# A change to a kernel

A Trainium2 kernel in raw Bass. Each change is traced through the code before it is run; then its result is given, and at the end why.

## The inputs

From the reference program:

~~~python
D_MODEL = 1024
BATCH = 1
SEQ = 512
DEPTH = 1
CHUNK = 64
D_MIX = D_MODEL
GM_GROUPS = 8
GM_GROUP_DIM = 64
GM_WIDTH = GM_GROUPS * GM_GROUP_DIM
GM_BLOCK = 128
DN_HEADS = 4
DN_HEAD_DIM = 128
DN_WIDTH = DN_HEADS * DN_HEAD_DIM
DN_CONV = 4
D_IN = 2 * GM_WIDTH + 4 * DN_WIDTH + 2 * DN_HEADS
D_FF = 2816
EPS = 1e-6
N_META = 16
BLOCK = 128
PAD = BLOCK - N_META
HEAD_DIM = 64
SB_HEADS = 8
SB_WIDTH = SB_HEADS * HEAD_DIM
SWA_Q_HEADS = 16
SWA_KV_HEADS = 2
SWA_GROUP = SWA_Q_HEADS // SWA_KV_HEADS
SWA_WIDTH = SWA_Q_HEADS * HEAD_DIM
SWA_KV_WIDTH = SWA_KV_HEADS * HEAD_DIM
WINDOW = 128
ROPE_THETA = 10000.0
RMS_EPS = 1e-6
SPLITS = (SB_WIDTH, SB_WIDTH, SB_WIDTH, SWA_WIDTH, SWA_KV_WIDTH, SWA_KV_WIDTH, SB_WIDTH, SWA_WIDTH, D_MODEL, D_MODEL)
IN_COLS = sum(SPLITS)
_drawn_inputs = setup_inputs
def setup_inputs(seed=0):
    out = dict(first_inputs(seed))
    for name, value in second_inputs(seed + 1).items():
        if name != "x":
            out[name + "_2"] = value
    return out
def setup_inputs(seed=0):
    import zlib
    import numpy as np
    out = dict(_drawn_inputs(seed))
    spreads = {}
    factors = {'gm_ln_g': 3.445,
     'gm_ln_b': 8.0,
     'dn_norm': 3.304,
     'ffn2_norm': 3.352,
     'norm_gain_2': 8.0,
     'attn_sinks_2': 8.0,
     'final_norm_gain_2': 2.702}
    for name, (base, spread) in spreads.items():
        noise = np.random.default_rng([zlib.crc32(name.encode()), seed]).standard_normal(out[name].shape)
        drawn = base * np.exp(spread * noise) if base else spread * noise
        out[name] = __import__('jax').numpy.asarray(drawn.astype(out[name].dtype))
    for name, factor in factors.items():
        out[name] = (out[name] * factor).astype(out[name].dtype)
    return out
~~~

## The kernel

This version passes the check below. Parts that the changes do not touch are left out, as marked.

~~~python
from contextlib import ExitStack
import numpy as np
import concourse.bass as bass
from concourse import mybir
P = 128
F32 = mybir.dt.float32
F32R = mybir.dt.float32r
ALU = mybir.AluOpType
ACT = mybir.ActivationFunctionType
AX_X = mybir.AxisListType.X
T = 512
D = 1024
KD = D // P
# ... lines 14 to 18 left out
META = 16
TM = META + T
CH = 64
NC = T // CH
H = 4
LEVELS = 6
GG = 8
HD = 64
NEG = -1e30
V_FFN1, V_MIX, V_FFN2, V_FIN1, V_N2, V_DN, V_CONV = 0, 8, 16, 24, 32, 40, 41
# ... lines 29 to 31 left out
N_MIX = N_FFN1 + 3 * FP
MIX_SLABS = (4, 5, 6, 7, 8, 9, 2, 3, 0, 1, 10, 11)
N_OUT1 = N_MIX + len(MIX_SLABS)
N_FFN2 = N_OUT1 + 4
# ... lines 36 to 40 left out
def constants():
# ... lines 42 to 44 left out
    ones = np.ones((P, P))
    base = [np.eye(P), ones, np.full((P, 8), 1e-6)]
    neg = lambda keep: np.where(keep, 0.0, NEG)
    mix = [same & (i <= j), same, (i // CH == 0) * ones, (i // CH == 1) * ones, neg(same & (i <= j)), neg(same & (j < i))]
# ... lines 49 to 51 left out
    att = [np.ones((P, 384)), j < i, neg(j < i), prev, own, (np.arange(T)[None, :] % META != META - 1) * np.ones((P, T))]
    half = HD // 2
    rot = np.zeros((P, P))
    for m in range(P):
        if m % HD < half:
# ... lines 57 to 60 left out
    for g in range(2):
        dup = np.zeros((P, P))
        for m in range(P):
            dup[g * HD + m % HD, m] = 1.0
# ... lines 65 to 70 left out
def program(nc, a, out):
    with ExitStack() as ctx:
        sem = lambda name: ctx.enter_context(nc.semaphore(name))
        cursor = [(nc.sbuf_base + 31) // 32 * 32]
        def sb(name, shape, dt=F32):
            t = nc.alloc_sbuf_tensor_at(name, shape, dt, offset=cursor[0])
            cursor[0] += (4 * int(np.prod(shape[1:])) + 31) // 32 * 32
            return t
# ... lines 79 to 85 left out
        ident, ones, epsc = base_c[:, 0:P], base_c[:, P:2 * P], base_c[:, 2 * P:2 * P + 1]
        rows_at = cursor[0]
        rows = sb("rows", [P, P])
        cols = sb("cols", [P, P])
# ... lines 90 to 94 left out
        sq = sb("sq", [P, 2, T])
        smalls_at = cursor[0]
        sumsq = sb("sumsq", [P, TM])
        gs = sb("gs", [P, 2, T])
# ... lines 99 to 101 left out
        sums2 = gs[:, 0]
# ... lines 103 to 128 left out
        vb = sb("vb", [P, H, T])
        kb_at = cursor[0]
        kb = sb("kb", [P, H, T])
        kd = sb("kd", [P, H, T])
        Z = sb("Z", [P, H, T])
# ... lines 134 to 140 left out
        zT = sb("zT", [P, 4, T])
# ... lines 142 to 163 left out
        yh = lambda k: ya_hi[:, k] if k < 4 else yb_hi[:, k - 4]
        yl = lambda k: ya_lo0[:] if k < 1 else ya_lo1[:, k - 1] if k < 4 else yb_lo[:, k - 4]
# ... lines 166 to 175 left out
        Qs = sb("Qs", [P, 4, T])
        Ks = sb("Ks", [P, 4, TM])
        Vs = sb("Vs", [P, TT, T])
        Vm = sb("Vm", [META, T])
        zs = sb("zs", [P, 12, T])
        qw_at = cursor[0]
        Qw = sb("Qw", [P, 8, T])
        Kw = sb("Kw", [P, 2, TM])
        Vw = sb("Vw", [P, TT, P])
        Vwm = sb("Vwm", [META, P])
        attm = sb("attm", [P, 1408])
        scan_mask, neg_diag, win_mask, meta_mask = attm[:, 0:512], attm[:, 512:640], attm[:, 640:896], attm[:, 896:1408]
        work_at = cursor[0]
        ropec = sb("ropec", [P, 5 * P + 2 * TM])
        rot_q = ropec[:, 0:P]
        dup_k = [ropec[:, (1 + 2 * g) * P:(2 + 2 * g) * P] for g in range(2)]
        rot_k = [ropec[:, (2 + 2 * g) * P:(3 + 2 * g) * P] for g in range(2)]
        cosT, sinT = ropec[:, 5 * P:5 * P + TM], ropec[:, 5 * P + TM:]
        kraw = sb("kraw", [P, TM])
        cursor[0] = work_at
        wT = sb("wT", [P, 2, T])
        argm = sb("argm", [P, T])
        ctok = sb("ctok", [P, 32])
        kblk = sb("kblk", [P, 4, 2 * META])
        wm = sb("wm", [P, 2, HD])
        wTm = sb("wTm", [META, T])
        assert cursor[0] <= nc.sbuf_usable_end
        cursor[0] = region
        g_lowt = sb("g_lowt", [P, 12, T])
        ost_at = region
        cursor[0] = qw_at
        g_hight = sb("g_hight", [P, 4, T])
        asb_hi = sb("asb_hi", [P, 4, T], F32R)
        asb_lo = sb("asb_lo", [P, 4, T], F32R)
        mg_lo = sb("mg_lo", [P, KD, T], F32R)
# ... lines 211 to 217 left out
        banks = [ctx.enter_context(nc.psum_tensor(f"bank{i}", [P, 512], F32)) for i in range(8)]
# ... lines 219 to 227 left out
        hi_done, split_done = sem("hi_done"), sem("split_done")
        eighths = sem("eighths")
        xT_mm, x_ready, cols_ready = sem("xT_mm"), sem("x_ready"), sem("cols_ready")
# ... lines 231 to 251 left out
        vn_mm, vn_done, su_mm, s_done, o_mm, f_ev, ya_mul = (
            sem(s) for s in ("vn_mm", "vn_done", "su_mm", "s_done", "o_mm", "f_ev", "ya_mul"))
        ob_done, ob_sq, ob_mm, ob_rn, ob_nrm, yb_done, y_hi, y_lo = (
            sem(s) for s in ("ob_done", "ob_sq", "ob_mm", "ob_rn", "ob_nrm", "yb_done", "y_hi", "y_lo"))
# ... lines 256 to 266 left out
        vw_mm, vg_done, kb_done = sem("vw_mm"), sem("vg_done"), sem("kb_done")
        pq_ev, pt_ev, th_done = sem("pq_ev"), sem("pt_ev"), sem("th_done")
# ... lines 269 to 271 left out
        def gain(q, d):
            at = (V_FFN1, V_MIX, V_FFN2, V_FG2)[q] + d
            return cols[:, at:at + 1]
# ... lines 275 to 278 left out
        vwf = gs[:].rearrange("p a b -> p (a b)")[:, 0:TM]
        w3 = lambda u: (gs[:, 0], gs[:, 1], hf[:, 0])[u % 3]
        block = ctx.enter_context(nc.Block())
        @block.sync
        def _(sp):
            def load(n, src, slot=None):
                slot = n % 2 if slot is None else slot
                if not isinstance(n, int) or n >= 2:
                    sp.wait_ge(split_done, n - 1)
# ... lines 288 to 329 left out
            columns(N_OUT1, a["w_out"][0], range(4))
# ... lines 331 to 349 left out
        def _(pool):
            parts = pool.alloc_register("high_parts")
            def split(n, slot, loads):
# ... lines 353 to 361 left out
                nc.gpsimd.tensor_tensor(w_lo[:, slot], raw[:, slot], w_hi[:, slot].bitcast(F32), ALU.subtract).then_inc(split_done, 1)
            pool.wait_ge(split_done, 1)
# ... lines 364 to 373 left out
            for h in range(H):
                e = (sq, hf)[h % 2]
# ... lines 376 to 379 left out
                nc.gpsimd.tensor_tensor(quarters(e[:, 0]), quarters(gs[:, 0]), over4(neg_incl), ALU.add).then_inc(arg_done, 1)
                nc.gpsimd.tensor_tensor(quarters(e[:, 1]), over4(neg_strict), quarters(gs[:, 0]), ALU.subtract).then_inc(arg_done, 1)
# ... lines 382 to 387 left out
            for t in range(TT):
                nc.gpsimd.tensor_scalar(vtok[:, t], vtok[:, t], mv[:, t, 0:1], rln[:, t:t + 1], ALU.subtract, ALU.mult).then_inc(ln_app, 1)
# ... lines 390 to 397 left out
        def _(act):
            A = nc.scalar.activation
            def high(q, d):
                act.wait_ge(x_ready, 8 * q + d + 1)
                nc.scalar.mul(xn_hi[:, d, META:TM], xT[:, d], gain(q, d)).then_inc(xhi_done, 1)
            def square(q, d):
                if 8 * q + d >= 2:
                    act.wait_ge(acc_done, 8 * q + d - 1)
                A(sq[:, d % 2], xT[:, d], ACT.Square).then_inc(sq_done, 1)
# ... lines 407 to 417 left out
            def ffn(base):
                def pair(i, guard):
                    for f in range(2):
                        act.wait_ge(f_gate, base + 2 * i + f + 1)
                        A(gs[:, f], gs[:, f], ACT.Silu).then_inc(f_silu, 1)
                    for f in range(2):
                        act.wait_ge(f_mul, base + 2 * i + f + 1)
                        dst = h_hi[:, bass.ds(2 * i + f, 1), :] if guard else h_hi[:, f:f + 1, :]
                        nc.scalar.copy(dst.rearrange("p a t -> p (a t)"), hf[:, f]).then_inc(f_hi, 1)
                pair(0, False)
                if base == 0:
                    act.wait_ge(meta_dve, 2)
                    nc.scalar.copy(xn_hi[:, :, 0:META], meta_f[:]).then_inc(meta_act, 1)
# ... lines 431 to 434 left out
            nc.scalar.copy(w_hi[:, 0], raw[:, 0]).then_inc(hi_done, 1)
            for name, r, n in (("mix_norm", V_MIX, 8), ("ffn2_norm", V_FFN2, 8), ("norm_gain_2", V_N2, 8), ("dn_norm", V_DN, 1)):
# ... lines 437 to 459 left out
            nc.scalar.copy(wba_hi[:, 0:KD * 8], wba[:].rearrange("p k c -> p (k c)")).then_inc(ba_split, 1)
            act.preload_act_table(ACT.Silu)
            for j in range(12):
                if j == 8:
# ... lines 464 to 480 left out
                    def l2_root(i):
# ... lines 482 to 484 left out
                        A(gs[:, i % 2], banks[4 + i % 2][:], ACT.Ln, bias=epsc).then_inc(l2rn, 1)
                        act.wait_ge(l2rn, 2 * i + 1)
                        A(gs[:, i % 2], gs[:, i % 2], ACT.Exp, scale=-0.5).then_inc(l2rn, 1)
                    for i in range(9):
                        if i < 8:
# ... lines 490 to 492 left out
                            A(sq[:, i % 2], qkv[:, i], ACT.Square).then_inc(l2sq, 1)
# ... lines 494 to 499 left out
            def gate_ev(j):
                t = j % 4
                act.wait_ge(eighths, 8 * (N_MIX + 6) + 4 * (j // 2) + 4)
                nc.scalar.mul(vtok[:, t, (j // 4) * SC:(j // 4 + 1) * SC], banks[(7, 0, 1, 7)[j // 2]][:, (j % 2) * SC:(j % 2 + 1) * SC],
                              rtok[:, t:t + 1]).then_inc(va_done, 1)
            for h in range(H):
# ... lines 506 to 511 left out
                nc.scalar.copy(gs[:, 0], banks[2][:]).then_inc(rs_done, 1)
# ... lines 513 to 515 left out
                A(gs[:, 1], gs[:, 0], ACT.Exp).then_inc(er_done, 1)
                for part, bias in ((0, s_ngc), (1, s_c[:, 0])):
                    act.wait_ge(arg_done, 2 * h + part + 1)
                    for p in range(4):
                        e = (sq, hf)[h % 2][:, part, p * P:(p + 1) * P]
                        A(e, e, ACT.Exp,
                          bias=bias[:, 4 * h + p:4 * h + p + 1]).then_inc(exp_done, 1)
                for j in ((0, 1), (2, 3), (), (4, 5, 6, 7))[h]:
                    gate_ev(j)
# ... lines 525 to 527 left out
            for g in range(2):
# ... lines 529 to 533 left out
                for level in range(1, LEVELS):
                    for hh in range(2):
# ... lines 536 to 539 left out
                        nc.scalar.copy(Pp[:, hh], banks[hh][:]).then_inc(pp_copy, 1)
            for h in range(H):
                act.wait_ge(nw_mm, h + 1)
                nc.scalar.mul(kb[:, h], banks[6 + h % 2][:], -1.0).then_inc(nw_done, 1)
            for c in range(NC):
                if c >= 4:
                    act.wait_ge(ya_mul, 4)
                    nc.scalar.copy(yh(c - 4), ya[:, c - 4]).then_inc(y_hi, 1)
                act.wait_ge(fz_ev, c + 1)
                if c < 4:
                    A(gs[:, c % 2], gs[:, c % 2], ACT.Gelu_apprx_tanh).then_inc(f_ev, 1)
# ... lines 551 to 577 stand in the diff
            root(3)
            act.wait_ge(r4_st, 2)
            A(gs[:, 1], gs[:, 1], ACT.Ln, bias=epsc, scale=1.0 / D).then_inc(r4_ln, 1)
            act.wait_ge(r4_ln, 1)
            A(gs[:, 1], gs[:, 1], ACT.Exp, scale=-0.5).then_inc(r4_ln, 1)
            act.wait_ge(rt_done, 2)
            for s in range(2):
                for t in range(TT):
                    if t % 2 == 0:
                        act.wait_ge(eighths, 8 * (N_P2 + 4 + s) + 2 * t + 4)
                    nc.scalar.mul(Vs[:, t, s * SC:(s + 1) * SC], banks[4 + t // 2][:, SC * (t % 2):SC * (t % 2) + SC], rtok[:, t:t + 1]).then_inc(pt_ev, 1)
                nc.scalar.copy(Vm[:, s * SC:(s + 1) * SC], banks[6][0:META, 0:SC]).then_inc(pt_ev, 1)
            act.wait_ge(vw_mm, 2)
            nc.scalar.copy(Vw[:].rearrange("p a b -> p (a b)"), banks[4][:]).then_inc(pt_ev, 1)
            nc.scalar.copy(Vwm[:], banks[6][0:META, 0:P]).then_inc(pt_ev, 1)
            act.preload_act_table_set("natural_log_exp_and_others")
            act.wait_ge(zm_mm, 1)
            A(sq[:, 0], banks[2][:], ACT.Abs).then_inc(am_st, 1)
            act.wait_ge(am_st, 1)
            A(sq[:, 0], sq[:, 0], ACT.Exp, scale=-1.0).then_inc(am_st, 1)
            act.wait_ge(am_st, 2)
            A(sq[:, 0], sq[:, 0], ACT.Ln, bias=1.0).then_inc(am_st, 1)
            act.wait_ge(gm_st, 1)
            for step in range(32 + 3):
                u = step
                if u < 32:
# ... lines 604 to 607 left out
                    A(sq[:, u % 2, 0:n], banks[u % 2][:, 0:n], ACT.Abs).then_inc(a_st, 1)
                    act.wait_ge(a_st, 3 * u + 1)
                    A(sq[:, u % 2, 0:n], sq[:, u % 2, 0:n], ACT.Exp, scale=-1.0).then_inc(a_st, 1)
                    act.wait_ge(a_st, 3 * u + 2)
                    A(sq[:, u % 2, 0:n], sq[:, u % 2, 0:n], ACT.Ln, bias=1.0).then_inc(a_st, 1)
# ... lines 613 to 622 left out
                if 0 <= u < 32:
# ... lines 624 to 627 left out
                    nc.scalar.copy(wT[:, u % 2, 0:n], banks[2 + u % 2][:, 0:n]).then_inc(e_done, 1)
                    if u % 4 == 3:
# ... lines 630 to 633 left out
                        nc.scalar.copy(wTm[:], banks[5][0:META, :]).then_inc(em_done, 1)
# ... lines 635 to 639 left out
            def tanh(m):
                act.wait_ge(f2_ev, 12 + m + 1)
                A(gt(m), gt(m), ACT.Tanh, scale=0.5).then_inc(th_done, 1)
            for step in range(32 + 3):
# ... lines 644 to 655 left out
                if 0 <= v < 32:
                    act.wait_ge(x2_mm, v + 1)
                    if v >= 2:
                        act.wait_ge(pv2_mm, v - 1)
                    if v % 4:
                        nc.scalar.copy(wT[:, v % 2, 0:256], banks[2 + v % 2][:, 0:256]).then_inc(e2_done, 1)
                        nc.scalar.copy(wT[:, v % 2, 256:512], banks[2 + v % 2][:, 256:512]).then_inc(e2_done, 1)
                    else:
                        w2 = wT[:, v % 2].rearrange("p (a b c) -> p a b c", a=2, b=2)
                        b2 = banks[2 + v % 2][:].rearrange("p (a b c) -> p a b c", a=2, b=2)
                        nc.scalar.copy(w2[:, :, 1], b2[:, :, 1]).then_inc(e2_done, 1)
# ... lines 667 to 678 stand in the diff
                nc.scalar.copy(xn_hi[:, j, META:TM], zs[:, 4 + j]).then_inc(a_hi, 1)
            act.wait_ge(a_lo, 12)
            for m in range(KD):
                act.wait_ge(mg_done, m + 1)
                nc.scalar.mul(mg_hi[:, m], gt(m), 0.5).then_inc(mghi_done, 1)
            for half in range(2):
                for t in range(TT):
                    act.wait_ge(eighths, 8 * (N_OUT2 + 2 * half + 1) + 2 * t + 2)
                    if half or t:
                        act.wait_ge(fsq_done, 4 * half + t)
                    A(sq[:, 0], banks[(4, 0)[half] + t][:], ACT.Square, accum_out=tiny[:, 2 * t + half:2 * t + half + 1]).then_inc(fsq_done, 1)
# ... lines 690 to 697 left out
        def _(dve):
            V = nc.vector
            def low(q, d):
                dve.wait_ge(xhi_done, 8 * q + d + 1)
                V.scalar_tensor_tensor(out=xn_lo[:, d, META:TM], in0=xT[:, d], scalar=gain(q, d), in1=xn_hi[:, d, META:TM].bitcast(F32),
                                       op0=ALU.mult, op1=ALU.subtract).then_inc(xlo_done, 1)
            def add_square(q, d):
                dve.wait_ge(sq_done, 8 * q + d + 1)
                if d == 0:
                    V.tensor_copy(sums, sq[:, 0]).then_inc(acc_done, 1)
# ... lines 708 to 718 stand in the diff
                    if d == 0:
                        V.tensor_copy(total, sq[:, i]).then_inc(acc_done, 1)
# ... lines 721 to 726 stand in the diff
            def ffn(base, n0, q):
                def pair(i, guard):
                    for f in range(2):
                        dve.wait_ge(eighths, 8 * (n0 + 2 * i) + 4 * f + 4)
                        if guard:
                            dve.wait_ge(f_mul, base + 2 * i + f - 1)
                        V.tensor_tensor(gs[:, f], banks[f][:], rstd[:], ALU.mult).then_inc(f_gate, 1)
                    for f in range(2):
                        dve.wait_ge(eighths, 8 * (n0 + 2 * i + 1) + 4 * f + 4)
# ... lines 736 to 740 left out
                        V.tensor_tensor(hf[:, f], hf[:, f], gs[:, f], ALU.mult).then_inc(f_mul, 1)
                    for f in range(2):
                        dve.wait_ge(f_mul, base + 2 * i + f + 1)
                        dve.wait_ge(f_hi, base + 2 * i + f + 1)
                        at = bass.ds(2 * i + f, 1) if guard else slice(f, f + 1)
                        V.tensor_tensor(h_lo[:, at, :].rearrange("p a t -> p (a t)"), hf[:, f],
                                        h_hi[:, at, :].bitcast(F32).rearrange("p a t -> p (a t)"), ALU.subtract).then_inc(f_lo, 1)
# ... lines 748 to 753 left out
                for d in range(KD + 1):
                    if d < KD:
                        dve.wait_ge(eighths, 8 * (n0 + 3 * FP - 1) + d + 1)
                        V.scalar_tensor_tensor(out=xT[:, d], in0=banks[(d + 4) % 8][:], scalar=0.5, in1=xT[:, d],
                                               op0=ALU.mult, op1=ALU.add).then_inc(x_ready, 1)
                    if d:
                        norm_step(q + 1, d - 1)
            dve.wait_ge(hi_done, 1)
            V.tensor_tensor(w_lo[:, 0], raw[:, 0], w_hi[:, 0].bitcast(F32), ALU.subtract).then_inc(split_done, 1)
            dve.wait_ge(xT_mm, 1)
            V.tensor_copy(cols[:, 0:KD], banks[7][:, 0:KD]).then_inc(cols_ready, 1)
            dve.wait_ge(cols_ready, 1)
            for d in range(KD + 1):
                if d < KD:
                    dve.wait_ge(xT_mm, d + 2)
                    V.tensor_copy(xT[:, d], banks[d][:]).then_inc(x_ready, 1)
                if d:
                    dve.wait_ge(x_ready, d)
                    low(0, d - 1)
            for d in range(KD):
                add_square(0, d)
            dve.wait_ge(meta_act, 3)
            V.tensor_scalar(meta_in[:], meta_in[:], tiny[0:META, 2:3], None, ALU.mult).then_inc(meta_dve, 1)
            def meta_split():
                dve.wait_ge(meta_mm, 1)
                V.tensor_copy(cols[:, KD:ROWS], banks[6][:, KD:ROWS]).then_inc(cols_ready, 1)
                dve.wait_ge(cols_ready, 2)
                V.tensor_tensor(cols[:, V_FG2:V_FG2 + KD], cols[:, V_FIN1:V_FIN1 + KD], cols[:, V_N2:V_N2 + KD], ALU.mult).then_inc(cols_ready, 1)
                V.tensor_tensor(meta_f[:], banks[5][:, 0:KD * META].rearrange("p (k m) -> p k m", k=KD),
                                cols[:, V_N2:V_N2 + KD].unsqueeze(2).to_broadcast([P, KD, META]), ALU.mult).then_inc(meta_dve, 1)
                dve.wait_ge(meta_act, 4)
                dve.wait_ge(meta_dve, 2)
                V.tensor_tensor(xn_lo[:, :, 0:META], meta_f[:], xn_hi[:, :, 0:META].bitcast(F32), ALU.subtract).then_inc(meta_dve, 1)
# ... lines 787 to 789 left out
            V.tensor_tensor(wba_lo[:, 0:KD * 8], wba[:].rearrange("p k c -> p (k c)"), wba_hi[:, 0:KD * 8].bitcast(F32), ALU.subtract).then_inc(ba_split, 1)
# ... lines 791 to 793 left out
            for j in range(12):
# ... lines 795 to 802 left out
                tap = lambda i: cols[:, V_CONV + 12 * i + j:V_CONV + 12 * i + j + 1]
# ... lines 804 to 820 left out
                if j == 7:
# ... lines 822 to 838 left out
                    V.tensor_tensor(s_kd, s_c[:, 1], s_c[:, 0], ALU.subtract).then_inc(dve_sm, 1)
                    dve.wait_ge(act_sm, 6)
                    V.tensor_tensor(s_be, s_beta, s_eg, ALU.mult).then_inc(dve_sm, 1)
                if j == 9:
                    for i in range(8):
                        dve.wait_ge(l2rn, 2 * i + 2)
                        V.scalar_tensor_tensor(out=qkv[:, i], in0=qkv[:, i], scalar=P ** -0.5 if i < 4 else 1.0, in1=gs[:, i % 2],
# ... lines 846 to 848 left out
            for h in range(H):
                at = slice(4 * h, 4 * h + 4)
                e = (sq, hf)[h % 2]
# ... lines 852 to 855 left out
                V.tensor_tensor(quarters(vb[:, h]), quarters(banks[6][:]), per_block(s_beta[:, at]), ALU.mult).then_inc(vb_done, 1)
# ... lines 857 to 860 left out
                V.tensor_tensor(qT(h), qT(h), gs[:, 1], ALU.mult).then_inc(qd_done, 1)
                dve.wait_ge(exp_done, 8 * h + 8)
                for p in range(4):
                    c = slice(p * P, (p + 1) * P)
# ... lines 865 to 867 left out
            for g in range(2):
                for hh in range(2):
# ... lines 870 to 875 left out
                    V.tensor_tensor(quarters(Tm[:, hh]), over4(ident), quarters(Mm[:, hh]), ALU.subtract).then_inc(t_init, 1)
                for hh in range(2):
                    h = 2 * g + hh
                    dve.wait_ge(z_mm0, h + 1)
                    V.tensor_tensor(quarters(Z[:, h]), over4(ident), quarters(banks[2 + hh][:]), ALU.subtract).then_inc(z_sub, 1)
                for level in range(LEVELS):
# ... lines 882 to 889 left out
                    for hh in range(2 if level else 0):
# ... lines 891 to 895 left out
                        V.tensor_tensor(Z[:, h], Z[:, h], banks[2 + hh][:], ALU.subtract).then_inc(z_sub, 1)
                        if level < LEVELS - 1:
                            V.tensor_tensor(Tm[:, hh], Tm[:, hh], banks[4 + hh][:], ALU.subtract).then_inc(t_sub, 1)
# ... lines 899 to 909 left out
            def ya_low(m):
                dve.wait_ge(y_hi, m + 1)
                V.tensor_tensor(yl(m), ya[:, m], yh(m).bitcast(F32), ALU.subtract).then_inc(y_lo, 1)
            for c in range(NC):
                r = slice(CH * (c % 2), CH * (c % 2) + CH)
                dve.wait_ge(vn_mm, c + 1)
                V.tensor_copy(vnew[r], banks[4][r]).then_inc(vn_done, 1)
                if c < NC - 1:
# ... lines 918 to 920 left out
                    else:
                        dve.wait_ge(s_done, c)
                        for h in range(H):
                            hc = slice(h * P, (h + 1) * P)
# ... lines 925 to 928 left out
                if 1 <= c <= 4:
                    dve.wait_ge(f_ev, c)
                    dve.wait_ge(ya_done, c)
                    V.tensor_tensor(ya[:, c - 1], ya[:, c - 1], gs[:, (c - 1) % 2], ALU.mult).then_inc(ya_mul, 1)
                if c > 4:
                    ya_low(c - 5)
                if c == NC - 1:
                    ya_low(3)
                    dve.wait_ge(o_mm, NC)
                    for h in range(H):
                        V.tensor_copy(vb[:, h], banks[h][:]).then_inc(ob_done, 1)
                dve.wait_ge(eighths, 8 * (N_MIX + 8) + 4 * c + 4)
# ... lines 941 to 957 stand in the diff
                    V.tensor_tensor(xT[:, m], xT[:, m], banks[m % 4][:], ALU.add).then_inc(x_ready, 1)
# ... lines 959 to 964 stand in the diff
            V.tensor_tensor(gs[:, 1], gs[:, 1], rstd[:], ALU.mult).then_inc(r4_st, 1)
            V.memset(factor[:, 0:META], 1.0).then_inc(f_done, 1)
            dve.wait_ge(r4_ln, 2)
            V.tensor_tensor(factor_t, rstd[:], gs[:, 1], ALU.mult).then_inc(f_done, 1)
            dve.wait_ge(f_done, 2)
            for j in range(4):
                dve.wait_ge(eighths, 8 * N_P2 + 4 * j + 4)
                V.scalar_tensor_tensor(out=Qs[:, j], in0=banks[j][:], scalar=0.125, in1=factor_t, op0=ALU.mult, op1=ALU.mult).then_inc(pq_ev, 1)
                if j == 0:
                    token_factor(2)
            for j in range(6):
                dst = Ks[:, j] if j < 4 else kraw[:] if j == 4 else vwf
                dve.wait_ge(eighths, 8 * (N_P2 + 2) + 4 * j + 4 if j < 4 else 8 * (N_P2 + 6) + 4 * (j - 4) + 4)
                if j == 4:
                    dve.wait_ge(sq_done, 40)
                    for d in range(KD):
                        V.scalar_tensor_tensor(out=xT[:, d], in0=xT[:, d], scalar=cols[:, V_FIN1 + d:V_FIN1 + d + 1], in1=rstd[:],
                                               op0=ALU.mult, op1=ALU.mult).then_inc(x_ready, 1)
                    dve.wait_ge(att_in, 32)
                for half in range(2):
                    hc = slice(264 * half, 264 * half + 264)
                    V.tensor_tensor(dst[:, hc], banks[2 * (j % 2) + half][:, 0:264], factor[:, hc], ALU.mult).then_inc(pq_ev, 1)
            def rope_k(g):
# ... lines 988 to 991 left out
                for half in range(2):
                    hc = slice(264 * half, 264 * half + 264)
                    V.tensor_tensor(hf[:, half, 0:264], banks[(5, 7)[half]][:, 0:264], sinT[:, hc], ALU.mult).then_inc(kr_st, 1)
                    V.tensor_tensor(Kw[:, g, hc], banks[2 + half][:, 0:264], cosT[:, hc], ALU.mult).then_inc(kr_st, 1)
                for half in range(2):
                    hc = slice(264 * half, 264 * half + 264)
                    dve.wait_ge(kr_st, 4 * g + 2 * half + 2)
                    V.tensor_tensor(Kw[:, g, hc], Kw[:, g, hc], hf[:, half, 0:264], ALU.add).then_inc(kr_done, 1)
            def q_ev(j):
                dve.wait_ge(eighths, 8 * (N_P2 + 7) + 4 * j + 4)
                if j >= 2:
                    dve.wait_ge(rot_mm, j - 1)
                    dve.wait_ge(rp_st, 2 * (j - 1))
# ... lines 1005 to 1010 stand in the diff
                if j < 7:
                    q_ev(j + 1)
                dve.wait_ge(rot_mm, j + 1)
                dve.wait_ge(pq_ev, 16 + j + 1)
                if j < 2:
                    dve.wait_ge(kr_done, 2 + 2 * j)
                else:
                    dve.wait_ge(rope_done, j - 1)
                V.tensor_tensor(hf[:, j % 2], banks[(6, 4)[j % 2]][:], sinT[:, META:], ALU.mult).then_inc(rp_st, 1)
                V.tensor_tensor(Qw[:, j], gs[:, j % 2], cosT[:, META:], ALU.mult).then_inc(rp_st, 1)
                dve.wait_ge(rp_st, 2 * j + 2)
                V.tensor_tensor(Qw[:, j], Qw[:, j], hf[:, j % 2], ALU.add).then_inc(rope_done, 1)
                if j == 0:
                    rope_k(1)
# ... lines 1025 to 1036 stand in the diff
            dve.wait_ge(gm_st, 1)
            V.tensor_tensor_scan(gs[:, 0, ::-1], meta_mask[:, ::-1], hf[:, 0, ::-1], 0.0, ALU.mult, ALU.add).then_inc(gm_st, 1)
            dve.wait_ge(gm_st, 2)
            V.tensor_tensor(argm[:], banks[2][:], gs[:, 0], ALU.subtract).then_inc(gm_st, 1)
            dve.wait_ge(gm_st, 3)
            for u in range(32 + 4):
                if u < 32:
                    n = (u % 4 + 1) * P
                    bank = banks[u % 2]
# ... lines 1046 to 1048 left out
                    V.scalar_tensor_tensor(out=hf[:, 1, 0:n], in0=bank[:, 0:n], scalar=0.0, in1=sq[:, u % 2, 0:n], op0=ALU.max, op1=ALU.add).then_inc(d_st, 1)
# ... lines 1050 to 1057 left out
                    V.tensor_tensor(w, bank[:, 0:n], w, ALU.subtract).then_inc(d_st, 1)
                    dve.wait_ge(d_st, 4 * u + 4)
                    V.tensor_tensor(w[:, n - P:n], w[:, n - P:n], neg_diag, ALU.add).then_inc(g_done, 1)
                    if u % 4 == 3:
# ... lines 1062 to 1064 left out
                        V.tensor_tensor(wm[:, h % 2].rearrange("p (a b) -> p a b", a=4), argm[:].rearrange("p (j t h m) -> p j h t m", j=4, t=4, h=2)[:, h // 2, h % 2],
                                        ctok[:, 4 * h:4 * h + 4].unsqueeze(2).to_broadcast([P, 4, META]), ALU.subtract).then_inc(tm_done, 1)
                if u < 32 and (3 * u + 3) // 8 > 3 * u // 8:
                    gate_ev(3 * u // 8)
# ... lines 1069 to 1077 left out
            for step in range(32 + 4):
                v = step
                if v < 32:
# ... lines 1081 to 1099 left out
                    V.tensor_tensor(tiny[:, c + 4:c + 6], tiny[:, c + 2:c + 4], tiny[:, 32 + 2 * j:34 + 2 * j], ALU.subtract).then_inc(s2_done, 1)
# ... lines 1101 to 1112 left out
                    for i in range(2):
                        ins = V.tensor_scalar(s2[:, i, o:], s2[:, i, o:], tiny[:, 26 + i:27 + i], None, ALU.mult)
                    ins.then_inc(pn_done, 1)
                if step < 32 and (3 * step + 3) // 8 > 3 * step // 8:
                    if step < 3:
                        dve.wait_ge(bz_done, 4)
                    gate_ev(12 + 3 * step // 8)
                if step >= 7 and step % 4 == 3:
                    j = (step - 7) // 4
# ... lines 1122 to 1132 stand in the diff
                V.tensor_tensor(xn_lo[:, j, META:TM], zs[:, 4 + j], xn_hi[:, j, META:TM].bitcast(F32), ALU.subtract).then_inc(a_lo, 1)
            dve.wait_ge(th_done, 16)
            for half in range(2):
                for m in range(4 * half, 4 * half + 4):
                    dve.wait_ge(eighths, 8 * (N_BR + 3 * half) + 2 * (m % 4) + 2)
                    V.scalar_tensor_tensor(out=gt(m), in0=gt(m), scalar=1.0, in1=banks[m % 2][:], op0=ALU.add, op1=ALU.mult).then_inc(sb_ev, 1)
                for m in range(4 * half, 4 * half + 4):
                    dve.wait_ge(eighths, 8 * (N_BR + 3 * half + 1) + 4 * (m % 4) + 4)
                    if m >= 2:
# ... lines 1142 to 1148 left out
                    V.scalar_tensor_tensor(out=mg_lo[:, m], in0=gt(m), scalar=0.5, in1=mg_hi[:, m].bitcast(F32), op0=ALU.mult, op1=ALU.subtract).then_inc(mglo_done, 1)
            dve.wait_ge(gain_done, 16)
            for t in range(TT):
# ... lines 1152 to 1154 left out
                for half in range(2):
                    c = slice(512 * half, 512 * half + 512)
# ... lines 1157 to 1159 left out
        def _(pe):
# ... lines 1161 to 1165 left out
            def feature_steps(n, f, k0, k1, bank):
                slot = n % 2
                if k0 == 0 and f == 0:
                    pe.wait_ge(split_done, n + 1)
# ... lines 1170 to 1174 left out
            def stat(q):
                pe.wait_ge(acc_done, 8 * q + 8 if q < 3 else 40)
                ins = mm1(banks[4][:], ones, sums, start=True, stop=True)
                if q == 3:
                    ins = mm1(banks[5][:], ones, sums2, start=True, stop=True)
                ins.then_inc(stat_mm, 1)
            def token_factor(from_):
                for t in range(TT):
                    ins = mm1(banks[7][:, t:t + 1], from_[:, t * P:(t + 1) * P], ident[:, 0:1], start=True, stop=True)
# ... lines 1184 to 1190 stand in the diff
                        c = k * SC + f * P
                        ins = three(banks[f][:], w_hi[:, n % 2, c:c + P], w_lo[:, n % 2, c:c + P], xn_hi[:, k, META:TM], xn_lo[:, k, META:TM],
# ... lines 1193 to 1199 stand in the diff
                        slot = (n0 + part) % 2
                        pe.wait_ge(split_done, n0 + 2 * i + part + 1)
                        if first and part == 0:
                            first_tiles(q, n0)
                            continue
                        for f in range(2):
                            if first:
                                pe.wait_ge(x_ready, 8 * q + 5 + 2 * part + f)
                            else:
# ... lines 1209 to 1221 left out
                def down(m, slot, first, last):
                    pe.wait_ge(split_done, n1 + m + 1)
                    pe.wait_ge(f_lo, base + 2 * m + 2)
                    for d in range(KD):
# ... lines 1226 to 1228 left out
                        for kk in range(2):
                            c = kk * D + d * P
                            at = slice(2 * m + kk, 2 * m + kk + 1) if isinstance(m, int) else bass.ds(2 * m + kk, 1)
# ... lines 1232 to 1266 left out
            def lengths(i0):
                for i in range(i0, min(i0 + 2, 8)):
# ... lines 1269 to 1273 left out
                    mm1(banks[4 + i % 2][:], ones, sq[:, i % 2], start=True, stop=True).then_inc(l2mm, 1)
            for j in range(12):
# ... lines 1276 to 1282 left out
                else:
                    pe.wait_ge(x_ready, 8 + 5 + j)
# ... lines 1285 to 1304 left out
                if j == 3:
                    pe.wait_ge(ba_split, 4)
                    for k in range(KD):
                        c = slice(8 * k, 8 * k + P)
# ... lines 1309 to 1315 left out
            def token_tile(n, t, bank, c0):
                c = slice(META + t * P, META + (t + 1) * P)
                for k in range(KD):
                    w = slice(k * SC, (k + 1) * SC)
# ... lines 1320 to 1325 left out
            def gate_tile(j):
                n, t = N_MIX + 6 + j // 4, j % 4
                if t == 0:
                    pe.wait_ge(split_done, n + 1)
# ... lines 1330 to 1334 left out
            pair = [slice(p * P, (p + 1) * P) for p in range(4)]
# ... lines 1336 to 1339 left out
            for h in range(H):
# ... lines 1341 to 1404 left out
            for h in range(H):
# ... lines 1406 to 1414 left out
            for m in range(4):
                for t in range(TT):
                    for half in range(2):
                        r = slice(CH * half, CH * half + CH)
# ... lines 1419 to 1421 left out
            for c in range(NC):
                p, r = c // 2, slice(CH * (c % 2), CH * (c % 2) + CH)
                cc = slice(c * CH, (c + 1) * CH)
# ... lines 1425 to 1429 left out
                for h in range(H):
                    hc = slice(h * P, (h + 1) * P)
                    ins = mm1(banks[4][:, hc], Z[:, h, p * P:(p + 1) * P], vb[:, h, p * P:(p + 1) * P], start=True, stop=c == 0)
# ... lines 1433 to 1435 left out
                if c:
                    for h in range(H):
# ... lines 1438 to 1445 left out
                if c < NC - 1:
                    for h in range(H):
                        ins = mm1(banks[5][:, h * P:(h + 1) * P], kd[r, h, p * P:(p + 1) * P], vnew[r, h * P:(h + 1) * P], start=True, stop=True)
                    ins.then_inc(su_mm, 1)
                for h in range(H):
                    ins = mm1(banks[h][:, cc], vnew[r, h * P:(h + 1) * P], atT(h)[r, cc], start=c == 0, stop=True)
                ins.then_inc(o_mm, 1)
                feature_steps(n, f, 4, KD, banks[6 + c % 2])
            def out_steps(m, k0, k1):
                n, f = N_OUT1 + m // 2, m % 2
                for k in range(k0, k1):
                    if m == 0:
                        pe.wait_ge(y_lo, k + 1)
                    c = k * SC + f * P
# ... lines 1460 to 1474 stand in the diff
                if m % 2 == 0:
                    pe.wait_ge(split_done, N_OUT1 + m // 2 + 1)
                pe.wait_ge(x_ready, 16 + m - 3)
                out_steps(m, 0, KD)
            ffn(2 * FP, N_FFN2, 2)
            for j in range(4):
                if j < 2:
                    if j == 0:
                        first_tiles(3, N_P2)
# ... lines 1484 to 1489 stand in the diff
                for half in range(2):
                    hc = slice(264 * half, 264 * half + 264)
                    for k in range(KD):
                        c = k * SC + f * P
                        ins = three(banks[b + half][:, 0:264], w_hi[:, n % 2, c:c + P], w_lo[:, n % 2, c:c + P], xn_hi[:, k, hc], xn_lo[:, k, hc], k == 0, k == KD - 1)
                        if half and k % 2:
                            ins.then_inc(eighths, 1)
            def value_tile(n, t, o, f0, width, incs):
                c = slice(0, P) if t is None else slice(META + t * P, META + (t + 1) * P)
                for k in range(KD):
                    w = slice(k * SC + f0, k * SC + f0 + width)
# ... lines 1501 to 1505 left out
            for j in range(4):
                n = N_P2 + 2 + j // 2
                if j % 2 == 0:
                    pe.wait_ge(split_done, n + 1)
                pe.wait_ge(pq_ev, (2, 4, 6, 8)[j])
                key_tile(n, j % 2, 2 * (j % 2))
            for s in range(2):
                n = N_P2 + 4 + s
                pe.wait_ge(split_done, n + 1)
# ... lines 1515 to 1520 left out
            pe.wait_ge(split_done, n + 1)
            pe.wait_ge(pq_ev, 10)
            key_tile(n, 0, 0)
            pe.wait_ge(pt_ev, 10)
            pe.wait_ge(pq_ev, 12)
# ... lines 1526 to 1536 left out
            def rotate_q(j):
                pe.wait_ge(pq_ev, 16 + j + 1)
# ... lines 1539 to 1542 left out
                mm1(banks[(6, 4)[j % 2]][:], rot_q, gs[:, j % 2], start=True, stop=True).then_inc(rot_mm, 1)
            pe.wait_ge(pq_ev, 16)
# ... lines 1545 to 1547 left out
            for j in range(8):
                if j >= 2:
                    pe.wait_ge(pq_ev, 16 + j - 1)
# ... lines 1551 to 1569 left out
            pe.wait_ge(kb_done, 3)
            for i in range(4 * TT):
                j, t, c = i // TT, i % TT, i * 2 * META
                ins = mm1(banks[2][:, c:c + 2 * META], Qs[:, j, t * P:(t + 1) * P], kblk[:, j], start=True, stop=True)
            ins.then_inc(zm_mm, 1)
            for step in range(32 + 3):
                u = step
                if u < 32:
                    h, t = u // 4, u % 4
                    r, j, n = slice(HD * (h % 2), HD * (h % 2) + HD), h // 2, (t + 1) * P
                    if u >= 2:
                        pe.wait_ge(g_done, u - 1)
                    else:
                        pe.wait_ge(pq_ev, 24)
                    mm1(banks[u % 2][:, 0:n], Qs[r, j, t * P:(t + 1) * P], Ks[r, j, META:META + n], start=True, stop=True).then_inc(z_mm, 1)
# ... lines 1585 to 1604 left out
                if 0 <= u < 32:
                    h, t = u // 4, u % 4
                    r, hc = slice(HD * (h % 2), HD * (h % 2) + HD), slice(HD * h, HD * h + HD)
# ... lines 1608 to 1622 left out
            for step in range(32 + 3):
                v = step
                if v < 32:
# ... lines 1626 to 1630 left out
                    for i in range(2):
                        r = slice(HD * i, HD * i + HD)
                        keys = slice(0, META + P) if t == 0 else slice(META + (t - 1) * P, META + (t + 1) * P)
# ... lines 1634 to 1658 left out
                if 0 <= v < 32:
# ... lines 1660 to 1666 left out
                    vc = slice(HD * (j // 4), HD * (j // 4) + HD)
                    for i in range(2):
                        o = banks[4 + j % 2][HD * i:HD * i + HD, t * P:(t + 1) * P]
# ... lines 1670 to 1679 left out
            for half in range(2):
                n = N_BR + 3 * half
                pe.wait_ge(split_done, n + 1)
# ... lines 1683 to 1701 left out
            pe.wait_ge(x_ready, 40)
            for s in range(4):
                n = N_OUT2 + s
                pe.wait_ge(split_done, n + 1)
                for t in range(TT):
                    o, c = out_bank(s, t), slice(t * P, (t + 1) * P)
                    for i in range(2):
                        mm1(o[:, i * P:(i + 1) * P], xT[:, 2 * s + i, c], ident, start=s % 2 == 0 and i == 0, stop=False, skip_group_check=True)
                    for k in range(KD):
                        if s == 0 and t == 0:
                            pe.wait_ge(mglo_done, k + 1)
                        w = slice(k * SC, (k + 1) * SC)
# ... lines 1714 to 1737 left out
~~~

## The check

Each version is built for the chip and then run in the instruction-level simulator with its race detector on. The run must end, and the outputs must be finite and agree with the reference within bounds. A version can fail by a data race, a semaphore race, a deadlock, NaN or inf, wrong values, a read of memory that it has not written, or a refusal by the build. The simulator fills memory that was never written with NaN and refuses most reads of bytes that still belong to an earlier tile.

## Change 1, to the kernel above

~~~diff
--- before.py
+++ after.py
@@ -551,27 +551,29 @@
                 else:
                     A(zT[:, c - 4], zT[:, c - 4], ACT.Silu).then_inc(f_ev, 1)
             act.preload_act_table_set("natural_log_exp_and_others")
-            for h in range(H + 1):
+            for h in range(H + 2):
                 if h < H:
                     act.wait_ge(ob_done, h + 1)
                     if h >= 2:
                         act.wait_ge(ob_mm, h - 1)
                     A(sq[:, h % 2], vb[:, h], ACT.Square).then_inc(ob_sq, 1)
-                if h:
-                    e = h - 1
+                e = h - 1
+                if 0 <= e < H:
                     act.wait_ge(ob_mm, e + 1)
                     if e >= 2:
                         act.wait_ge(ob_nrm, e - 1)
                     A(gs[:, e % 2], banks[4 + e % 2][:], ACT.Ln, bias=epsc, scale=1.0 / P).then_inc(ob_rn, 1)
                     act.wait_ge(ob_rn, 2 * e + 1)
                     A(gs[:, e % 2], gs[:, e % 2], ACT.Exp, scale=-0.5).then_inc(ob_rn, 1)
-            for h in range(H):
-                act.wait_ge(yb_done, h + 1)
-                nc.scalar.copy(yh(4 + h), vb[:, h]).then_inc(y_hi, 1)
+                e = h - 2
+                if e >= 0:
+                    act.wait_ge(yb_done, e + 1)
+                    nc.scalar.copy(yh(4 + e), vb[:, e]).then_inc(y_hi, 1)
             norm(2)
             ffn(2 * FP)
             for d in range(KD):
                 high(3, d)
+            for d in range(KD):
                 act.wait_ge(acc_done, 24 + 2 * d)
                 A(sq[:, 0], xT[:, d], ACT.Square).then_inc(sq_done, 1)
                 A(sq[:, 1], xT[:, d], ACT.Square, scale=cols[:, V_FIN1 + d:V_FIN1 + d + 1]).then_inc(sq_done, 1)
@@ -667,12 +669,12 @@
                         nc.scalar.copy(w2[0:META, :, 0], b2[0:META, :, 0]).then_inc(e2_done, 1)
                 if step < 32 and (3 * step + 3) // 8 > 3 * step // 8:
                     tanh(3 * step // 8)
-            for m in range(12, 16):
-                tanh(m)
             act.wait_ge(pv2_mm, 32)
             for j in range(4):
                 act.wait_ge(bz_done, j + 1)
                 nc.scalar.copy(asb_hi[:, j], zs[:, j]).then_inc(a_hi, 1)
+            for m in range(12, 16):
+                tanh(m)
             act.wait_ge(eighths, 8 * N_BR)
             for j in range(8):
                 act.wait_ge(o2_done, j + 1)
@@ -708,11 +710,7 @@
                 else:
                     dve.wait_ge(acc_done, 8 * q + d)
                     V.tensor_tensor(sums, sums, sq[:, d % 2], ALU.add).then_inc(acc_done, 1)
-            def norm_step(q, d):
-                dve.wait_ge(x_ready, 8 * q + d + 1)
-                low(q, d)
-                if q < 3:
-                    return add_square(q, d)
+            def add_squares(d):
                 for i, total in enumerate((sums, sums2)):
                     n = 24 + 2 * d + i
                     dve.wait_ge(sq_done, n + 1)
@@ -721,6 +719,11 @@
                     else:
                         dve.wait_ge(acc_done, n - 1)
                         V.tensor_tensor(total, total, sq[:, i], ALU.add).then_inc(acc_done, 1)
+            def norm_step(q, d):
+                dve.wait_ge(x_ready, 8 * q + d + 1)
+                low(q, d)
+                if q < 3:
+                    add_square(q, d)
             def token_factor(n):
                 dve.wait_ge(rt_mm, n)
                 V.tensor_copy(rtok[:], banks[7][:, 0:TT]).then_inc(rt_done, 1)
@@ -941,17 +944,19 @@
                 if 2 <= c < 4:
                     dve.wait_ge(ya_mul, c - 1)
                 V.tensor_tensor(gs[:, c % 2] if c < 4 else zT[:, c - 4], banks[6 + c % 2][:], rstd[:], ALU.mult).then_inc(fz_ev, 1)
-            for h in range(H):
-                dve.wait_ge(ob_rn, 2 * h + 2)
-                V.scalar_tensor_tensor(out=vb[:, h], in0=vb[:, h], scalar=cols[:, V_DN:V_DN + 1], in1=gs[:, h % 2],
-                                       op0=ALU.mult, op1=ALU.mult).then_inc(ob_nrm, 1)
-                dve.wait_ge(ob_nrm, h + 1)
-                dve.wait_ge(f_ev, 4 + h + 1)
-                V.tensor_tensor(vb[:, h], vb[:, h], zT[:, h], ALU.mult).then_inc(yb_done, 1)
-            for h in range(H):
-                dve.wait_ge(y_hi, 4 + h + 1)
-                dve.wait_ge(yb_done, h + 1)
-                V.tensor_tensor(yl(4 + h), vb[:, h], yh(4 + h).bitcast(F32), ALU.subtract).then_inc(y_lo, 1)
+            for h in range(H + 1):
+                if h < H:
+                    dve.wait_ge(ob_rn, 2 * h + 2)
+                    V.scalar_tensor_tensor(out=vb[:, h], in0=vb[:, h], scalar=cols[:, V_DN:V_DN + 1], in1=gs[:, h % 2],
+                                           op0=ALU.mult, op1=ALU.mult).then_inc(ob_nrm, 1)
+                    dve.wait_ge(ob_nrm, h + 1)
+                    dve.wait_ge(f_ev, 4 + h + 1)
+                    V.tensor_tensor(vb[:, h], vb[:, h], zT[:, h], ALU.mult).then_inc(yb_done, 1)
+                e = h - 1
+                if e >= 0:
+                    dve.wait_ge(y_hi, 4 + e + 1)
+                    dve.wait_ge(yb_done, e + 1)
+                    V.tensor_tensor(yl(4 + e), vb[:, e], yh(4 + e).bitcast(F32), ALU.subtract).then_inc(y_lo, 1)
             for m in range(KD + 1):
                 if m < KD:
                     dve.wait_ge(eighths, 8 * N_OUT1 + 4 * m + 4)
@@ -959,6 +964,8 @@
                 if m:
                     norm_step(2, m - 1)
             ffn(2 * FP, N_FFN2, 2)
+            for d in range(KD):
+                add_squares(d)
             dve.wait_ge(rstd_done, 4)
             V.tensor_tensor(gs[:, 1], banks[5][:], rstd[:], ALU.mult).then_inc(r4_st, 1)
             dve.wait_ge(r4_st, 1)
@@ -1005,6 +1012,12 @@
                 else:
                     dve.wait_ge(vw_mm, 2)
                 V.scalar_tensor_tensor(out=gs[:, j % 2], in0=banks[j % 2][:], scalar=0.125, in1=factor_t, op0=ALU.mult, op1=ALU.mult).then_inc(pq_ev, 1)
+            V.memset(kblk[:], 0.0).then_inc(kb_done, 1)
+            dve.wait_ge(kb_done, 1)
+            dve.wait_ge(pq_ev, 12)
+            for half in range(2):
+                r = slice(HD * half, HD * half + HD)
+                V.tensor_copy(kblk[r, :, META * half:META * half + META], Ks[r, :, 0:META]).then_inc(kb_done, 1)
             rope_k(0)
             q_ev(0)
             for j in range(8):
@@ -1025,12 +1038,6 @@
             def gate_ev(t):
                 dve.wait_ge(eighths, 8 * (N_P2 + 11) + 4 * t + 4)
                 V.tensor_tensor(zs[:, t] if t < 12 else gt(t - 12), banks[6 + t % 2][:], factor_t, ALU.mult).then_inc(f2_ev, 1)
-            V.memset(kblk[:], 0.0).then_inc(kb_done, 1)
-            dve.wait_ge(kb_done, 1)
-            dve.wait_ge(pq_ev, 12)
-            for half in range(2):
-                r = slice(HD * half, HD * half + HD)
-                V.tensor_copy(kblk[r, :, META * half:META * half + META], Ks[r, :, 0:META]).then_inc(kb_done, 1)
             dve.wait_ge(am_st, 3)
             dve.wait_ge(rope_done, 8)
             V.scalar_tensor_tensor(out=hf[:, 0], in0=banks[2][:], scalar=0.0, in1=sq[:, 0], op0=ALU.max, op1=ALU.add).then_inc(gm_st, 1)
@@ -1122,11 +1129,11 @@
                     dve.wait_ge(pv2_mm, 4 * j + 4)
                     dve.wait_ge(zsilu, 5 + j)
                     V.tensor_tensor(zs[:, 4 + j], zs[:, 4 + j], banks[4 + j % 2][:], ALU.mult).then_inc(o2_done, 1)
-            for t in range(24, 28):
-                gate_ev(t)
             for j in range(4):
                 dve.wait_ge(a_hi, j + 1)
                 V.tensor_tensor(asb_lo[:, j], zs[:, j], asb_hi[:, j].bitcast(F32), ALU.subtract).then_inc(a_lo, 1)
+            for t in range(24, 28):
+                gate_ev(t)
             for j in range(8):
                 dve.wait_ge(a_hi, 4 + j + 1)
                 dve.wait_ge(o2_done, j + 1)
@@ -1184,7 +1191,7 @@
                 ins.then_inc(rt_mm, 1)
             def first_tiles(q, n):
                 pe.wait_ge(split_done, n + 1)
-                pe.wait_ge(x_ready, 8 * q + 6)
+                pe.wait_ge(x_ready, 8 * q + 6 if q else 2)
                 for k in range(KD):
                     pe.wait_ge(xlo_done, 8 * q + k + 1)
                     for f in range(2):
@@ -1193,7 +1200,8 @@
                                     k == 0, k == KD - 1)
                         if k == KD - 1:
                             ins.then_inc(eighths, 4)
-                stat(q)
+                if q < 3:
+                    stat(q)
             def ffn(base, n0, q):
                 def pair(i, first):
                     for part, freed in ((0, f_gate), (1, f_up)):
@@ -1460,15 +1468,16 @@
                     ins = three(banks[m % 4][:], w_hi[:, n % 2, c:c + P], w_lo[:, n % 2, c:c + P], yh(k), yl(k), k == 0, k == KD - 1)
                 if k1 == KD:
                     ins.then_inc(eighths, 4)
-            for h in range(H):
-                if h % 2 == 0:
-                    pe.wait_ge(split_done, N_OUT1 + h // 2 + 1)
-                pe.wait_ge(ob_done, h + 1)
-                out_steps(h, 0, 4)
-                pe.wait_ge(ob_sq, h + 1)
-                if h >= 2:
-                    pe.wait_ge(ob_rn, 2 * h - 3)
-                mm1(banks[4 + h % 2][:], ones, sq[:, h % 2], start=True, stop=True).then_inc(ob_mm, 1)
+            for m in range(4):
+                if m % 2 == 0:
+                    pe.wait_ge(split_done, N_OUT1 + m // 2 + 1)
+                pe.wait_ge(ob_done, m + 1)
+                out_steps(m, 0, 4)
+                for h in ((0, 1), (2, 3), (), ())[m]:
+                    pe.wait_ge(ob_sq, h + 1)
+                    if h >= 2:
+                        pe.wait_ge(ob_rn, 2 * h - 3)
+                    mm1(banks[4 + h % 2][:], ones, sq[:, h % 2], start=True, stop=True).then_inc(ob_mm, 1)
             for m in range(4):
                 out_steps(m, 4, KD)
             for m in range(4, KD):
@@ -1484,6 +1493,8 @@
                     continue
                 pe.wait_ge(x_ready, 24 + 5 + j)
                 feature_steps(N_P2 + j // 2, j % 2, 0, KD, banks[j])
+                if j == 2:
+                    stat(3)
             pe.wait_ge(f_done, 2)
             token_factor(factor_t)
             def key_tile(n, f, b):
~~~

### Trace

1. The hunks in order.
 - ACT: the output norm loop becomes `range(H + 2)` and absorbs the `yh(4 + e)` copies (sq, gs, vb, banks 4/5; ob_*, yb_done, y_hi). `high(3, d)` for all d now precedes the final squares.
 - ACT: `tanh(12..15)` moves behind the `asb_hi` copies.
 - DVE: `add_squares(d)` is split out of `norm_step` and runs after `ffn(2 * FP, ...)`.
 - DVE: the yb loops merge into one of H + 1 trips.
 - DVE: the kblk memset and its two copies move from after the rope work to before `rope_k(0)`.
 - DVE: `asb_lo` moves before `gate_ev(24..27)`.
 - PE: `first_tiles` waits on x_ready 2 when q is 0, and skips `stat` for q 3. The ob matmuls are grouped (0,1),(2,3). `stat(3)` follows j == 2.

2. ACT output norm. Can the new interleaving block? Trip 0 squares head 0. Trip 1 squares head 1, then waits ob_mm 1. PE at m = 0 needs ob_done 1 and ob_sq 1 and 2, both given without ob_mm, so it issues both matmuls. Trip 2 waits ob_mm 1, squares head 2, takes the root of head 1 and waits yb_done 1. DVE gives that after ob_rn 2 and f_ev 5, both already issued. Trip 3 waits ob_mm 2, squares head 3, then needs ob_mm 3. PE at m = 1 gives it after ob_sq 3 and ob_rn >= 1. Head 3 needs ob_sq 4 and ob_rn >= 3. Trip 4 finishes head 3, trip 5 copies head 3. No cycle.

3. Banks 4 and 5 in that phase. Bank 5 is now written for head 1 at m = 0. Its last reader is the DVE state update, before the `ob_done` copies in program order, and ob_sq 2 needs ob_done 2. Bank 4 for head 2 waits ob_rn 1, which the `Ln` read of bank 4 posts. Closed.

4. Merged yb loop on DVE. Trip 1 does head 1, needing ob_rn 4, then waits y_hi 5. ACT posts y_hi 5 in trip 2 after yb_done 1, without needing head 1's y_lo. Trip 4 waits y_hi 8, posted in ACT trip 5 after yb_done 4. PE's `y_lo, k + 1` counts still name chunks in order 4..7. The layout of yb_hi and yb_lo is left out; nothing printed conflicts.

5. Final squares. ACT at d = 0 waits acc_done 24, reached by the first three norms of 8 each. DVE then consumes sq_done 25 and 26, giving acc_done 25 and 26. ACT at d = 1 waits 26. At d = 7 it waits 38 and the total ends at 40. `stat(3)` waits 40 after the bank 2 tiles. DVE reaches `add_squares` only after all eight down banks are read, so banks 4 and 5 are free. PE needs nothing from `stat(3)` for j = 2, and j = 3 waits x_ready 32. `xT` is rescaled only after sq_done 40. Closed.

6. `first_tiles(0)` with x_ready 2. Banks 0 and 1 hold xT columns 0 and 1, and DVE reads them before x_ready 1 and 2. Each k still waits xlo_done k + 1, which follows xhi_done. `stat(0)` writes bank 4 after acc_done 8, past the bank 4 copy. The next part waits x_ready 7 and 8 for its banks. Closed.

7. Tail reorder. ACT now waits bz_done and pv2_mm 32 before tanh 12..15. DVE waits a_hi before gates 24..27. The first four a_hi copies need no gate from 24 on by any printed line. asb_lo lies over Kw, Vw, Vwm and part of attm, and its source copies follow pv2_mm 32. Closed on the printed lines.

8. kblk move. Who owns its bytes? From work_at: ropec has 5*128 + 2*528 = 1696 floats, bytes 0..6784. Then `cursor[0] = work_at`. wT takes 2*512*4 = 4096 bytes, argm 2048 up to 6144, ctok 128 up to 6272, kblk 4*32*4 = 512 up to 6784. All sizes are multiples of 32. So kblk is bytes 6272..6784 of the same area.

9. sinT starts at float 640 + 528 = 1168, byte 4672, and ends at 6784. kblk starts (6272 - 4672)/4 = 400 columns into it. So kblk is exactly sinT[:, 400:528].

10. Before, the memset came after `for j in range(8)` of the q rotation, when sinT was dead. Now it comes ahead of `rope_k(0)`, `rope_k(1)` and every `sinT[:, META:]` read. Does the table load land later and restore it? DVE already waited `att_in, 32` at key j == 4, ahead of the kraw and vwf evacuations; no printed reload stands between. So sinT columns 400..527 hold zeros and meta keys when they are read.

11. Is the new read ordered against the new writes? The writes are memset (kb_done 1), then two `V.tensor_copy(kblk[r, ...])` raising kb_done to 2 and 3. DVE waits only `kb_done, 1`. In `rope_k(0)`, half 0 reads sinT 0..263; half 1 reads `sinT[:, 264:528]`, which takes in both copies' targets. Lines 988 to 991 are left out, but rope_k's waits for PE work could rest on pq_ev counts up to 16, all posted before the memset. The printed consumer of kb_done 3 is PE's wait ahead of the later kblk matmuls. No printed wait between the second copy and the half 1 read covers kb_done 3.

12. Does DVE program order suffice? The Trainium skill's VectorE page states that the drain does not make a same-engine read after write safe, and that a semaphore is one of the things that does. It also says one intervening instruction removed the stale read on silicon, and half 0 supplies two. That is a timing observation; no semaphore orders the pair. This kernel itself puts `dve.wait_ge(kb_done, 1)` between memset and copy and `kr_st` before the Kw addition. The copy-to-read pair is such an unordered access.

13. Whatever the timing, the rotated keys and queries for late tokens use a spoiled sine, finite but wrong. That would show at the output comparison, later than a race report at the half 1 read.

14. Weighing: the other moves close. The kblk move destroys live sinT columns on every schedule, so a pass is not expected. The first thing met should be the unordered write of kblk followed by the read of the same bytes as sinT in `rope_k(0)`, a data race. Wrong values are the fallback if the detector takes DVE's order as enough.

Verdict before the run: it fails with a data race (chance of passing: 3 in 100).

### Result

The version read memory that it had not written, or went out of bounds.

~~~text
RuntimeError: Attempt to read data for sbuf tensor ropec_116 (id: 73) accessed memory that's potentially conflicting with
  - kblk_121 (line 76, 
~~~

## Trying a fix

Steps 8 to 10 found it: `kblk_121` overwrites live `sinT` columns of `ropec_116`, whose read is refused; the message is cut after `line 76,`. The early memset needs bytes outside `ropec` and `kraw`; allocating `kblk` behind `kraw` supplies them and keeps the move.

~~~diff
--- before.py
+++ after.py
@@ -193,9 +193,9 @@
         cosT, sinT = ropec[:, 5 * P:5 * P + TM], ropec[:, 5 * P + TM:]
         kraw = sb("kraw", [P, TM])
+        kblk = sb("kblk", [P, 4, 2 * META])
         cursor[0] = work_at
         wT = sb("wT", [P, 2, T])
         argm = sb("argm", [P, T])
         ctok = sb("ctok", [P, 32])
-        kblk = sb("kblk", [P, 4, 2 * META])
         wm = sb("wm", [P, 2, HD])
         wTm = sb("wTm", [META, T])
~~~

From work_at, kblk takes bytes 8896 to 9408, clear of ropec, kraw and the later work tiles. From qw_at it ends at 38208, inside the 40960 that mg_lo already reaches, so space should suffice. wm and wTm slide down 512 bytes onto ropec and kraw, but are written after the rotations. The main risk is a left-out tile still in use on the new bytes, or a second fault among the other moves. Chance of passing: 83 in 100.

The patched version passed the check.

The run confirms that `kblk` on bytes clear of `ropec` and `kraw` ends the refusal, that the space suffices, and that the other moves hold together; the patched version was not run on a chip. The patch cures the fault and keeps the early memset. It gives up the byte sharing of `kblk` with `ropec`. Moving only the `kblk` writes behind the q rotation would also mend it, but undo that part of the change.

## Why change 1 failed

The deciding rule is that most reads of bytes which now belong to another tile are refused; it comes from the stated check. Before the change the `kblk` writes followed the q rotation loop, where `dve.wait_ge(rp_st, 2 * j + 2)` had waited for each `sinT` read of the queries, and `kr_st` in `rope_k` for those of the keys. On a chip (not run) the code's addresses settle it: the sine columns for tokens 384 to 511 are overwritten, giving wrong rotations.

The trace in hindsight. Steps 8 to 10 reached the cause with correct arithmetic. Steps 11 and 12 are right that no printed wait covers the pair. Step 14 chose the wrong first failure: it called a race the first thing met and left the ownership check out of account. `ropec` and `kblk` are separate `sb(...)` tensors over the same bytes, so a wait on `kb_done` 3 would leave the refusal in place; ordering was not the deciding question.

Step 13 placed wrong values at the output, though the refused read ends the run earlier. The race suspected in step 11 is absent from the patched version, where `kblk` and `sinT` no longer share bytes.

To carry over. When a write to a buffer is moved earlier, add up byte offsets from every reset of `cursor[0]` and find the last read of each tensor it overlies. If the shared bytes are still read through the overlaid tensor afterwards, with no new write of them through it first, expect this simulator to refuse most such reads on ownership, even where a semaphore orders the pair.
